# A change to a kernel

A Trainium2 kernel in raw Bass. Each change is traced through the code before it is run; then its result is given, and at the end why.

## The inputs

From the reference program:

~~~python
D_MODEL = 2048
BATCH = 1
SEQ = 256
DEPTH = 2
N_A_LAYERS = max(1, DEPTH // 2)
N_B_LAYERS = DEPTH - N_A_LAYERS
D_SGU = D_MODEL
SGU_CHUNK = 128
SGU_GROUPS = 16
SGU_GROUP_DIM = D_SGU // SGU_GROUPS
HEAD_DIM = 128
N_HEADS = D_MODEL // HEAD_DIM
MOBA_BLOCK = 256
MOBA_TOPK = 3
Q_CHUNK = 8
D_FF = -(-8 * D_MODEL // (3 * 256)) * 256
EPS = 1e-6
kernel_name = "yoco_sgu_moba_hybrid"
_drawn_inputs = setup_inputs
def setup_inputs(seed: int = 0) -> dict:
    key = jax.random.key(seed)
    ks = iter(jax.random.split(key, 32))
    f32 = jnp.float32
    nrm = lambda shape, scale: jax.random.normal(next(ks), shape, f32) * scale
    gain = lambda shape: 1.0 + 0.02 * jax.random.normal(next(ks), shape, f32)
    return {
        "x": jax.random.normal(next(ks), (BATCH, SEQ, D_MODEL), f32),
        "a_norm": gain((N_A_LAYERS, D_MODEL)),
        "a_w_in": nrm((N_A_LAYERS, D_MODEL, 2 * D_SGU), D_MODEL ** -0.5),
        "a_ln_g": gain((N_A_LAYERS, D_SGU)),
        "a_ln_b": nrm((N_A_LAYERS, D_SGU), 0.02),
        "a_w_s": nrm((N_A_LAYERS, SGU_GROUPS, SGU_CHUNK, SGU_CHUNK), SGU_CHUNK ** -0.5),
        "a_b_s": gain((N_A_LAYERS, SGU_GROUPS, SGU_CHUNK)),
        "a_w_out": nrm((N_A_LAYERS, D_SGU, D_MODEL), D_SGU ** -0.5),
        "kv_norm": gain((D_MODEL,)),
        "w_k": nrm((D_MODEL, D_MODEL), D_MODEL ** -0.5),
        "w_v": nrm((D_MODEL, D_MODEL), D_MODEL ** -0.5),
        "k_norm": gain((HEAD_DIM,)),
        "b_norm": gain((N_B_LAYERS, D_MODEL)),
        "b_w_q": nrm((N_B_LAYERS, D_MODEL, D_MODEL), D_MODEL ** -0.5),
        "b_q_norm": gain((N_B_LAYERS, HEAD_DIM)),
        "b_w_o": nrm((N_B_LAYERS, D_MODEL, D_MODEL), D_MODEL ** -0.5),
        "ffn_norm": gain((DEPTH, D_MODEL)),
        "ffn_w_gate": nrm((DEPTH, D_MODEL, D_FF), D_MODEL ** -0.5),
        "ffn_w_up": nrm((DEPTH, D_MODEL, D_FF), D_MODEL ** -0.5),
        "ffn_w_down": nrm((DEPTH, D_FF, D_MODEL), D_FF ** -0.5),
    }
def setup_inputs(seed=0):
    import zlib
    import numpy as np
    out = dict(_drawn_inputs(seed))
    spreads = {}
    factors = {'a_norm': 3.049,
     'a_ln_g': 7.11,
     'a_ln_b': 6.998,
     'a_b_s': 4.636,
     'kv_norm': 8.0,
     'k_norm': 8.0,
     'b_norm': 8.0,
     'b_q_norm': 8.0,
     'ffn_norm': 3.37}
    for name, (base, spread) in spreads.items():
        noise = np.random.default_rng([zlib.crc32(name.encode()), seed]).standard_normal(out[name].shape)
        drawn = base * np.exp(spread * noise) if base else spread * noise
        out[name] = __import__('jax').numpy.asarray(drawn.astype(out[name].dtype))
    for name, factor in factors.items():
        out[name] = (out[name] * factor).astype(out[name].dtype)
    return out
~~~

## The kernel

This version passes the check below. Parts that the changes do not touch are left out, as marked.

~~~python
from contextlib import ExitStack
import concourse.bass as bass
from concourse import mybir
F32 = mybir.dt.float32
F32R = mybir.dt.float32r
ACT = mybir.ActivationFunctionType
ALU = mybir.AluOpType
AX_X = mybir.AxisListType.X
P = 128
CH = 512
HG = 2
RAW = 4
RING = 4
# ... lines 14 to 18 left out
class Tally:
    def __init__(self, engine, sem):
        self.engine, self.sem = engine, sem
        self.base = self.n = self.per = 0
        self.i = None
    def inc(self, instruction):
        instruction.then_inc(self.sem, 1)
        self.n += 1
        return instruction
    def wait(self):
        count = self.base + self.n
        self.engine.wait_ge(self.sem, count if self.i is None else self.i * self.per + count)
    def enter(self, i, per, first=0):
        self.base, self.n = self.base + self.n - first * per, 0
# ... lines 33 to 36 left out
def yoco_kernel(nc, x, a_norm, a_w_in, a_ln_g, a_ln_b, a_w_s, a_b_s, a_w_out, kv_norm, w_k, w_v, k_norm,
                b_norm, b_w_q, b_q_norm, b_w_o, ffn_norm, ffn_w_gate, ffn_w_up, ffn_w_down, out):
    _, S, D = x.shape
    F = ffn_w_gate.shape[2]
    G = a_w_s.shape[1]
    TT = S // P
    KB = D // P
    FB = F // P
    NC = D // CH
    NF = F // CH
    HPC = CH // P
    assert TT == 2 and KB == 16 and NC == 4 and G == KB and HPC == 4 and k_norm.shape[0] == P
    assert a_w_s.shape[2] == P and FB % 4 == 0 and (2 * FB // HG) % RING == 0
    PHASES = [("v", NC, KB), ("u", NC, KB), ("wout", NC, KB), ("gu0", 2 * NF, KB), ("down0", NC, FB),
              ("qkv", 3 * NC, KB), ("wo", NC, KB), ("gu1", 2 * NF, KB), ("down1", NC, FB)]
    hg_before, slot_before = {}, {}
    hg, slots = 0, [0] * RAW
    for name, units, kb in PHASES:
        hg_before[name], slot_before[name] = hg, list(slots)
        hg += units * kb // HG
        per_body = (1 if kb == KB else 2) * kb // (2 * HG)
        for g in range(units * kb // (2 * HG)):
# ... lines 59 to 72 left out
    x_tiles = x[0, :, :].rearrange("(t p) n -> p t n", p=P)
    out_tiles = out[0, :, :].rearrange("(t p) n -> p t n", p=P)
    with ExitStack() as ctx:
        def sb(name, shape, dt, scope=ctx):
            return scope.enter_context(nc.sbuf_tensor(name, shape, dt))
        def sem(name):
            return ctx.enter_context(nc.semaphore(name))
        sb("edge_low", [P, (-FIRST % LINE) // 4], F32)
        raw = sb("raw", [P, RAW, 2 * HG, CH], F32)
        w_hi = sb("w_hi", [P, RING, HG, CH], F32R)
        w_lo = sb("w_lo", [P, RING, HG, CH], F32R)
        a_hi = sb("a_hi", [P, KB, S], F32R)
        a_lo = sb("a_lo", [P, KB, S], F32R)
        res = sb("res", [P, TT, D], F32)
        stage = sb("stage", [P, TT, CH], F32)
        ident = sb("ident", [P, P], F32)
        junk_b = sb("junk_b", [P, CH], mybir.dt.bfloat16)
        gains = sb("gains", [P, 6 * KB], F32)
        head_gain = sb("head_gain", [P, 2], F32)
# ... lines 92 to 103 left out
        A_NORM, KV_NORM, B_NORM, FFN0, FFN1, B_S = (n * KB for n in range(6))
        with ExitStack() as part:
            g_hi = sb("g_hi", [P, KB, S], F32R, part)
            g_lo = sb("g_lo", [P, KB, S], F32R, part)
# ... lines 108 to 111 left out
            u_nat = sb("u_nat", [P, TT, CH], F32, part)
        with ExitStack() as part:
            w_s_nat = sb("w_s_nat", [P, G, P], F32, part)
            junk_a = sb("junk_a", [P, D], F32, part)
            rows = sb("rows", [5 * KB, P], F32, part)
            a_row = sb("a_row", [KB, P], F32, part)
        with ExitStack() as part:
            h_hi = sb("h_hi", [P, FB, S], F32R, part)
            h_lo = sb("h_lo", [P, FB, S], F32R, part)
        with ExitStack() as part:
            o_hi = sb("o_hi", [P, KB, S], F32R, part)
            o_lo = sb("o_lo", [P, KB, S], F32R, part)
            val = sb("val", [P, TT, D], F32, part)
            k_nat = sb("k_nat", [P, TT, HPC, P], F32, part)
            q_nat = sb("q_nat", [P, TT, HPC, P], F32, part)
            kT = sb("kT", [P, HPC, S], F32, part)
            qT = sb("qT", [P, HPC, S], F32, part)
            sq_nat = sb("sq_nat", [P, TT, HPC, P], F32, part)
            mask = sb("mask", [P, 3, P], F32, part)
            score = sb("score", [P, 3, P], F32, part)
            prob = sb("prob", [P, 3, P], F32, part)
# ... lines 133 to 139 stand in the diff
        w_used = sem("w_used")
        staged = sem("staged")
        transposed = sem("transposed")
        lhs_hi = sem("lhs_hi")
        lhs_lo = sem("lhs_lo")
        res_saved = sem("res_saved")
        x_landed = [sem(f"x_landed{c}") for c in range(NC)]
# ... lines 147 to 152 stand in the diff
        sums_ready = sem("sums_ready")
        ms_ready = sem("ms_ready")
        rstd_ready = sem("rstd_ready")
        wsT_done, wsT_ready = sem("wsT_done"), sem("wsT_ready")
        v_ready, mv_ready, ln_rstd_ready, ln_done = sem("v_ready"), sem("mv_ready"), sem("ln_rstd_ready"), sem("ln_done")
        u_ready, mixed = sem("u_ready"), sem("mixed")
        silu_ready = sem("silu_ready")
        val_ready = sem("val_ready")
        kq_raw, kq_squared, kq_ss, kq_rs = sem("kq_raw"), sem("kq_squared"), sem("kq_ss"), sem("kq_rs")
        kq_normed, kq_transposed, kq_ready = sem("kq_normed"), sem("kq_transposed"), sem("kq_ready")
        scored, maxed, exped = sem("scored"), sem("maxed"), sem("exped")
        probT_done, probT_ready, pv_done, head_out = sem("probT_done"), sem("probT_ready"), sem("pv_done"), sem("head_out")
        pool_step, act_step, dve_step = sem("pool_step"), sem("act_step"), sem("dve_step")
        stored = sem("stored")
        block = ctx.enter_context(nc.Block())
        @block.sync
        def _(sp):
            def load(slot, src, prev_hg):
                if prev_hg is not None:
                    sp.wait_ge(lo_split, prev_hg)
                sp.dma_start(raw[:, slot, :, :], src).then_inc(raw_landed[slot], 16)
            def load_unit(w, col, hg0, after_down=False):
                for j in range(KB // 4):
                    back = 2 if after_down and j < 2 else 6
                    load(j, w[:, 4 * j:4 * j + 4, bass.ds(col, CH)], hg0 + 2 * j - back)
            sp.dma_start(a_row[:, :], a_norm[0, :].rearrange("(k p) -> k p", p=P)).then_inc(a_row_landed, 16)
# ... lines 179 to 186 stand in the diff
                load(j, w_in_v[:, 4 * j:4 * j + 4, 0:CH], None)
            with sp.Fori(1, NC) as i:
                load_unit(w_in_v, i * CH, i * 8)
            with sp.Fori(0, NC) as i:
                load_unit(w_in_u, i * CH, i * 8 + hg_before["u"])
            with sp.Fori(0, NC) as i:
                load_unit(w_out_k, i * CH, i * 8 + hg_before["wout"])
            def gate_up(layer):
                base = hg_before[f"gu{layer}"]
                with sp.Fori(0, NF) as i:
                    load_unit(w_gate_k[layer], i * CH, i * 16 + base)
                    load_unit(w_up_k[layer], i * CH, i * 16 + (base + 8))
            def down(layer):
                base = hg_before[f"down{layer}"]
                per = FB // 4
                for c0 in range(0, NC, 2):
                    for g in range(2 * per):
                        hg0 = base + c0 * FB // HG + 2 * g
# ... lines 205 to 207 left out
                        load(g % RAW, w_down_k[layer][:, k:k + 4, c * CH:(c + 1) * CH], hg0 - back)
# ... lines 209 to 214 left out
            with sp.Fori(1, NC) as i:
                load_unit(w_v_k, i * CH, i * 24 + base)
                load_unit(w_k_k, i * CH, i * 24 + (base + 8))
                load_unit(w_q_k, i * CH, i * 24 + (base + 16))
            for n, (c, g) in enumerate(WO_FIRST):
                load(n % RAW, w_o_k[:, 4 * g:4 * g + 4, c * CH:(c + 1) * CH], hg_before["wo"] + 2 * n - 6)
            with sp.Fori(2, NC) as i:
                load_unit(w_o_k, i * CH, i * 8 + hg_before["wo"])
            gate_up(1)
            down(1)
            for c in range(NC):
                sp.wait_ge(staged, batches["out"] + c + 1 - NC)
                sp.dma_start(out_tiles[:, :, c * CH:(c + 1) * CH], res[:, :, c * CH:(c + 1) * CH])\
                    .then_inc(stored, 16)
            sp.wait_ge(stored, 16 * NC)
        @block.gpsimd
        def _(pool):
            step = Tally(pool, pool_step)
            step.inc(nc.gpsimd.memset(ident[:, :], 0.0))
            step.inc(nc.gpsimd.memset(power[:, :], -0.5))
# ... lines 235 to 240 stand in the diff
                nc.gpsimd.tensor_tensor(dst, dst, power[:, 0:dst.shape[1]], ALU.pow).then_inc(done, 1)
            def norm(n):
                pool.wait_ge(ms_ready, n + 1)
                inverse_root(rstd[:, n, :], rstd[:, n, :], 1.0 / D, EPS, rstd_ready)
            norm(0)
            pool.dma_start(w_s_nat[:, :, :], a_w_s[0, :, :, :].rearrange("g t s -> t g s")).then_inc(ws_landed, 16)
            pool.dma_start(ln_gain[:, :], a_ln_g[0, :].partition_broadcast(P)).then_inc(ln_landed, 16)
            pool.dma_start(ln_bias[:, :], a_ln_b[0, :].partition_broadcast(P)).then_inc(ln_landed, 16)
            pool.wait_ge(ws_landed, 16)
            nc.gpsimd.affine_select(out=w_s_nat[:, :, :], in_=w_s_nat[:, :, :], compare_op=ALU.is_ge, fill=0.0,
                                    base=0, pattern=[[0, G], [-1, P]], channel_multiplier=1).then_inc(ws_masked, 1)
            pool.wait_ge(mv_ready, 1)
# ... lines 253 to 260 left out
            def head_norms(i):
                for n, (scale, eps) in enumerate(((1.0 / P, EPS), (1.0, EPS * P))):
                    pool.wait_ge(kq_ss, i * 2 + (n + 1))
                    src = head_ss[:, n, :, :].rearrange("p t h -> p (t h)")
                    dst = head_rs[:, n, :, :].rearrange("p t h -> p (t h)")
                    inverse_root(dst, src, scale, eps, kq_rs)
            for i in range(NC):
                head_norms(i)
            norm(3)
        @block.scalar
        def _(act):
            step = Tally(act, act_step)
            slot_n = list(slot_before["v"])
# ... lines 274 to 281 stand in the diff
                src = raw[:, raw_slot, (j % 2) * HG:(j % 2 + 1) * HG, :]
                dst = w_hi[:, j % RING, :, :]
                if gain is None:
                    nc.scalar.activation(dst, src, ACT.Copy).then_inc(hi_split, 1)
                    return
                for k in range(HG):
                    kb = HG * (j % (KB // HG)) + k
                    ins = nc.scalar.activation(dst[:, k, :], src[:, k, :], ACT.Copy,
                                               scale=gains[:, gain + kb:gain + kb + 1])
                ins.then_inc(hi_split, 1)
            def unit(m0, counts, hooks, j0=0, n=KB // HG, gain=None):
                for j in range(n):
# ... lines 294 to 302 left out
            def lhs_hi_part(b, hi, kb, gain=None, banks=tr):
                act.wait_ge(transposed, b + 1)
                for j in range(2):
                    if gain is None:
                        dst = hi[:, bass.ds(kb + 2 * j, 2), :].rearrange("p k s -> p (k s)")
                        ins = nc.scalar.activation(dst, banks[j][:, :], ACT.Copy)
                    else:
                        for k in range(2):
                            kk = kb + 2 * j + k
                            ins = nc.scalar.activation(hi[:, kk, :], banks[j][:, k * S:(k + 1) * S], ACT.Copy,
                                                       scale=gains[:, gain + kk:gain + kk + 1])
                ins.then_inc(lhs_hi, 1)
            def save_chunk(n, c, b):
                act.wait_ge(staged, b + 1 - NC)
                nc.scalar.activation(res[:, :, c * CH:(c + 1) * CH], stage[:, :, :], ACT.Copy)
                step.inc(nc.scalar.activation(junk_b[:, :], stage[:, 0, :], ACT.Square,
                                              accum_out=sums[:, n, 0, c:c + 1]))
# ... lines 320 to 343 stand in the diff
                act.wait_ge(w_used, hg_before["v"] + 8 * (c + 1))
                act.wait_ge(rstd_ready, 1)
                for t in range(TT):
                    ins = nc.scalar.activation(v_nat[:, t, c * CH:(c + 1) * CH], acc[c % 2][t][:, :],
                                               ACT.Gelu_apprx_tanh, scale=rstd[:, 0, t:t + 1])
                ins.then_inc(v_ready, 1)
            def x_squares(t):
                if t:
                    step.wait()
# ... lines 353 to 368 stand in the diff
                else:
                    hooks = {3: [lambda c=c: read_v(c - 1)]}
                unit(hg_before["v"] + 8 * c, landed(NC, n=c), hooks)
            advance(NC)
            def take_wsT():
                act.wait_ge(wsT_done, 1)
                for n, bank in enumerate((tr[0], tr[1], acc[2][0], acc[2][1])):
                    ins = nc.scalar.activation(w_sT[:, 4 * n:4 * n + 4, :].rearrange("p g s -> p (g s)"),
                                               bank[:, :], ACT.Copy)
                ins.then_inc(wsT_ready, 1)
            def read_u(c):
                act.wait_ge(w_used, hg_before["u"] + 8 * (c + 1))
                if c:
                    act.wait_ge(staged, c)
                for t in range(TT):
                    ins = nc.scalar.activation(u_nat[:, t, :], acc[c % 2][t][:, :],
                                               ACT.Gelu_apprx_tanh, scale=rstd[:, 0, t:t + 1])
# ... lines 386 to 392 left out
            for c in range(NC):
                hooks = {3: [lambda c=c: save_chunk(1, c - 1, batches["x1"] + c - 1) if c else read_u(NC - 1)],
                         7: [lambda c=c: lhs_hi_part(batches["x1"] + c - 1, a_hi, HPC * (c - 1), FFN0) if c
# ... lines 396 to 398 left out
            def gate_up(layer, norm, last_save, last_lhs):
                base, b0 = hg_before[f"gu{layer}"], batches[f"h{layer}"]
                def read_gate(i):
# ... lines 402 to 404 left out
                    for t in range(TT):
                        ins = nc.scalar.activation(stage[:, t, :], acc[0][t][:, :], ACT.Silu,
                                                   scale=rstd[:, norm, t:t + 1])
                    ins.then_inc(silu_ready, 1)
                def body(i, first):
                    n = 0 if first else 2
                    gate_hooks = {3: [last_save] if first else [],
                                  7: [last_lhs] if first else
                                  [lambda: lhs_hi_part(i + (b0 - 1), h_hi, i * HPC - HPC)]}
                    ii = None if first else i
# ... lines 415 to 420 left out
            gate_up(0, 1, lambda: save_chunk(1, NC - 1, batches["x1"] + NC - 1),
                    lambda: lhs_hi_part(batches["x1"] + NC - 1, a_hi, HPC * (NC - 1), FFN0))
            def down(layer):
                base, b0 = hg_before[f"down{layer}"], batches["x2"]
                n = FB // HG
                for c in range(NC):
# ... lines 427 to 438 left out
                    elif layer == 0:
                        hooks = {3: [lambda c=c: save_chunk(2, c - 1, b0 + c - 1)],
                                 7: [lambda c=c: lhs_hi_part(b0 + c - 1, a_hi, HPC * (c - 1))]}
# ... lines 442 to 446 left out
            def read_val(i):
                act.wait_ge(w_used, i * 24 + (base + 8))
                act.wait_ge(rstd_ready, 3)
                for t in range(TT):
                    ins = nc.scalar.activation(val[:, t, bass.ds(i * CH, CH)], acc[0][t][:, :], ACT.Copy,
                                               scale=rstd[:, 2, t:t + 1])
                ins.then_inc(val_ready, 1)
            def read_kq(i, n):
                act.wait_ge(w_used, i * 24 + (base + 16 + 8 * n))
                dst = (k_nat, q_nat)[n]
                for t in range(TT):
                    ins = nc.scalar.activation(dst[:, t, :, :].rearrange("p h d -> p (h d)"), acc[1 + n][t][:, :],
                                               ACT.Copy, scale=rstd[:, 2, t:t + 1])
                ins.then_inc(kq_raw, 1)
                act.wait_ge(kq_raw, i * 2 + (n + 1))
                if n == 0:
                    if not isinstance(i, int):
# ... lines 464 to 469 left out
            def take_kqT(i, n):
                act.wait_ge(kq_transposed, i * 2 + (n + 1))
                dst = (kT, qT)[n]
                for j in range(2):
                    ins = nc.scalar.activation(dst[:, 2 * j:2 * j + 2, :].rearrange("p h s -> p (h s)"),
                                               tr[j][:, :], ACT.Copy, scale=head_gain[:, n:n + 1])
                ins.then_inc(kq_ready, 1)
            def exps(i, h):
                act.wait_ge(maxed, i * HPC + (h + 1))
                for t, (a, b) in enumerate(((0, 1), (1, 3))):
# ... lines 480 to 483 left out
            def take_probT(i, h):
                act.wait_ge(probT_done, i * HPC + (h + 1))
                nc.scalar.activation(probT[:, :, :].rearrange("p n s -> p (n s)"), tr[1][:, 0:3 * P], ACT.Copy)\
# ... lines 487 to 496 left out
            def qkv_body(i, first):
                ii = None if first else i
                hooks = {} if first else attention_hooks(i - 1)
                hooks[3] = [lambda: save_chunk(2, NC - 1, batches["x2"] + NC - 1)] if first else [lambda: read_kq(i - 1, 1)]
                if first:
                    hooks[7] = [lambda: lhs_hi_part(batches["x2"] + NC - 1, a_hi, HPC * (NC - 1))]
                    act.wait_ge(hgain_landed, 32)
                hooks[11] = [lambda: read_val(i)] + hooks.get(11, [])
                hooks[19] = hooks.get(19, []) + [lambda: read_kq(i, 0)]
                for n, gain in enumerate((KV_NORM, KV_NORM, B_NORM)):
# ... lines 507 to 518 left out
            unit(hg_before["wo"], [16 * (slot_n[n % RAW] + n // RAW + 1) for n in range(len(WO_FIRST))], hooks, n=16)
            def x3(c):
                return [lambda: save_chunk(3, c, batches["x3"] + c)]
            def x3_hi(c):
                return [lambda: lhs_hi_part(batches["x3"] + c, a_hi, HPC * c, FFN1)]
            unit(hg_before["wo"] + 16, landed(NC, n=2), {1: x3(0), 7: x3_hi(0) + x3(1)})
            unit(hg_before["wo"] + 24, landed(NC, n=3), {3: x3_hi(1) + x3(2), 7: x3_hi(2)})
            advance(NC)
            gate_up(1, 3, lambda: save_chunk(3, NC - 1, batches["x3"] + NC - 1),
                    lambda: lhs_hi_part(batches["x3"] + NC - 1, a_hi, HPC * (NC - 1), FFN1))
            down(1)
        @block.vector
# ... lines 531 to 536 stand in the diff
                if gain is None:
                    nc.vector.tensor_tensor(lo, src, hi, ALU.subtract).then_inc(lo_split, 1)
                    return
                for k in range(HG):
                    kb = HG * (j % (KB // HG)) + k
                    ins = nc.vector.scalar_tensor_tensor(
                        out=lo[:, k, :], in0=src[:, k, :], scalar=gains[:, gain + kb:gain + kb + 1],
                        in1=hi[:, k, :], op0=ALU.mult, op1=ALU.subtract)
                ins.then_inc(lo_split, 1)
            def unit(m0, hooks, j0=0, n=KB // HG, gain=None):
                for j in range(n):
                    split(m0 + j, j0 + j, gain)
                    for work in hooks.get(j, ()):
                        work()
            def lhs_lo_part(b, hi, lo, kb, gain=None, banks=tr):
                dve.wait_ge(lhs_hi, b + 1)
                for j in range(2):
                    if gain is None:
                        h = hi[:, bass.ds(kb + 2 * j, 2), :].rearrange("p k s -> p (k s)").bitcast(F32)
                        dst = lo[:, bass.ds(kb + 2 * j, 2), :].rearrange("p k s -> p (k s)")
                        ins = nc.vector.tensor_tensor(dst, banks[j][:, :], h, ALU.subtract)
                    else:
                        for k in range(2):
                            kk = kb + 2 * j + k
                            ins = nc.vector.scalar_tensor_tensor(
                                out=lo[:, kk, :], in0=banks[j][:, k * S:(k + 1) * S],
                                scalar=gains[:, gain + kk:gain + kk + 1], in1=hi[:, kk, :].bitcast(F32),
                                op0=ALU.mult, op1=ALU.subtract)
                ins.then_inc(lhs_lo, 1)
            def add_residual(phase, n_hg, c, b, saved, in_place=False, done=None):
# ... lines 567 to 571 left out
                for t in range(TT):
                    old = res[:, t, c * CH:(c + 1) * CH]
                    ins = nc.vector.tensor_tensor(old if in_place else stage[:, t, :], acc[c % 2][t][:, :], old,
# ... lines 575 to 580 left out
            def x_lo_part(c):
                lhs_lo_part(c, a_hi, a_lo, HPC * c, A_NORM, x_banks[c])
# ... lines 583 to 585 left out
            def v_stats(c):
                dve.wait_ge(v_ready, c + 1)
                for t in range(TT):
                    step.inc(nc.vector.bn_stats(ln_stats[:, t, c, :], v_nat[:, t, c * CH:(c + 1) * CH]))
# ... lines 590 to 594 left out
            def layer_norm(c):
                dve.wait_ge(ln_rstd_ready, 1)
                dve.wait_ge(ln_landed, 32)
                part = slice(c * CH, (c + 1) * CH)
                for t in range(TT):
                    step.inc(nc.vector.tensor_scalar(v_nat[:, t, part], v_nat[:, t, part], ln_mv[:, t, 0:1],
                                                     ln_rstd[:, t:t + 1], ALU.subtract, ALU.mult))
                step.wait()
                for t in range(TT):
                    step.inc(nc.vector.tensor_tensor(v_nat[:, t, part], v_nat[:, t, part], ln_gain[:, part], ALU.mult))
                step.wait()
                for t in range(TT):
                    ins = nc.vector.tensor_tensor(v_nat[:, t, part], v_nat[:, t, part], ln_bias[:, part], ALU.add)
                ins.then_inc(ln_done, 1)
            def gate(c):
                dve.wait_ge(mixed, c + 1)
                dve.wait_ge(u_ready, c + 1)
                dve.wait_ge(transposed, batches["gated"] + c)
                for t in range(TT):
                    for g in range(HPC):
                        cols = slice(g * P, (g + 1) * P)
                        col = B_S + HPC * c + g
                        ins = nc.vector.scalar_tensor_tensor(
# ... lines 618 to 637 stand in the diff
                    hooks = {5: [lambda c=c: v_stats(c - 1)]}
                unit(hg_before["v"] + 8 * c, hooks)
            dve.wait_ge(gains_ready, 2)
            for c in range(NC):
                if c == 0:
                    hooks = {5: [lambda: v_stats(NC - 1)], 7: [lambda: layer_norm(0)]}
                else:
                    hooks = {5: [lambda c=c: layer_norm(c)],
                             7: [lambda c=c: gate(c - 1),
                                 lambda c=c: lhs_lo_part(batches["gated"] + c - 1, g_hi, g_lo, HPC * (c - 1))]}
                unit(hg_before["u"] + 8 * c, hooks)
            for c in range(NC):
# ... lines 650 to 652 left out
                else:
                    hooks = {3: [lambda c=c: add_residual("wout", 8, c - 1, batches["x1"] + c - 1, c - 1)],
                             7: [lambda c=c: lhs_lo_part(batches["x1"] + c - 1, a_hi, a_lo, HPC * (c - 1), FFN0)]}
                unit(hg_before["wout"] + 8 * c, hooks)
            def gate_up(layer, norm, first_hooks):
                base, b0 = hg_before[f"gu{layer}"], batches[f"h{layer}"]
                def hidden(i, u_end):
                    dve.wait_ge(w_used, u_end)
                    dve.wait_ge(silu_ready, i + (NF * layer + 1))
                    for t in range(TT):
                        ins = nc.vector.scalar_tensor_tensor(
                            out=stage[:, t, :], in0=acc[1][t][:, :], scalar=rstd[:, norm, t:t + 1],
                            in1=stage[:, t, :], op0=ALU.mult, op1=ALU.mult)
                    ins.then_inc(staged, 1)
                def body(i, first):
                    hooks = first_hooks if first else {
# ... lines 669 to 676 left out
            def down(layer, hidden):
                base = hg_before[f"down{layer}"]
                n = FB // HG
                for c in range(NC):
# ... lines 681 to 684 left out
                    elif layer == 0:
                        hooks = {3: [lambda c=c: add_residual("down0", n, c - 1, batches["x2"] + c - 1, NC + c - 1)],
                                 7: [lambda c=c: lhs_lo_part(batches["x2"] + c - 1, a_hi, a_lo, HPC * (c - 1))]}
# ... lines 688 to 690 left out
            hidden = gate_up(0, 1, {
                3: [lambda: add_residual("wout", 8, NC - 1, batches["x1"] + NC - 1, NC - 1)],
                7: [lambda: total_squares(1, NC),
                    lambda: lhs_lo_part(batches["x1"] + NC - 1, a_hi, a_lo, HPC * (NC - 1), FFN0)]})
# ... lines 695 to 700 left out
            def norm_heads(i, n):
# ... lines 702 to 704 left out
                nc.vector.tensor_tensor(nat, nat, rs, ALU.mult).then_inc(kq_normed, 1)
            def maxima(i, h):
                dve.wait_ge(scored, i * HPC + (h + 1))
                step.inc(nc.vector.tensor_tensor(score[:, :, :].rearrange("p n s -> p (n s)"), tr[0][:, 0:3 * P],
                                                 mask[:, :, :].rearrange("p n s -> p (n s)"), ALU.add))
                step.wait()
                for t, (a, b) in enumerate(((0, 1), (1, 3))):
# ... lines 712 to 714 left out
            def head_output(i, h):
# ... lines 716 to 722 left out
                for t in range(TT):
                    ins = nc.vector.tensor_scalar(stage[:, t, h * P:(h + 1) * P], tr[1][:, t * P:(t + 1) * P],
                                                  row_inv[:, t:t + 1], None, ALU.mult)
# ... lines 726 to 736 left out
            def qkv_body(i, first):
                if first:
                    hooks = {3: [lambda: add_residual("down0", FB // HG, NC - 1, last_x2, 2 * NC - 1)],
                             7: [lambda: total_squares(2, 2 * NC),
                                 lambda: lhs_lo_part(last_x2, a_hi, a_lo, HPC * (NC - 1))]}
# ... lines 742 to 745 left out
                for n, gain in enumerate((KV_NORM, KV_NORM, B_NORM)):
# ... lines 747 to 750 left out
            with dve.Fori(1, NC) as i:
                step.enter(i, 2 * HPC, first=1)
# ... lines 753 to 762 left out
                done = 14 if c == 0 else None
                return [lambda: add_residual("wo", 8, c, batches["x3"] + c, 2 * NC + c, done=done)]
            def x3_lo(c):
                return [lambda: lhs_lo_part(batches["x3"] + c, a_hi, a_lo, HPC * c, FFN1)]
            unit(hg_before["wo"] + 16, {1: x3(0), 7: x3_lo(0) + x3(1)})
            unit(hg_before["wo"] + 24, {3: x3_lo(1) + x3(2), 7: x3_lo(2)})
            hidden = gate_up(1, 3, {
                3: [lambda: add_residual("wo", 8, NC - 1, batches["x3"] + NC - 1, 3 * NC - 1)],
                7: [lambda: total_squares(3, 3 * NC),
                    lambda: lhs_lo_part(batches["x3"] + NC - 1, a_hi, a_lo, HPC * (NC - 1), FFN1)]})
            down(1, hidden)
            add_residual("down1", FB // HG, NC - 1, 0, 0, in_place=True)
# ... lines 775 to 783 stand in the diff
                                         start=kb == 0, stop=False)
                        nc.tensor.matmul(acc[s][t][:, :], hi[:, kb, tok], w_lo[:, slot, k, :],
                                         start=False, stop=False)
                        ins = nc.tensor.matmul(acc[s][t][:, :], lo[:, kb, tok], w_hi[:, slot, k, :],
                                               start=False, stop=kb == HG * n - 1)
                ins.then_inc(w_used, 1)
            def unit(m0, hi, lo, s, hooks={}, lhs_waits={}, j0=0, n=KB // HG):
                for j in range(n):
                    if j in lhs_waits:
                        pe.wait_ge(lhs_lo, lhs_waits[j])
                    half_group(m0 + j, hi, lo, s, j, (j0 + j) % RING, n)
                    for work in hooks.get(j, ()):
                        work()
            def transpose_batch(b, src=None, banks=tr):
                if src is None:
                    pe.wait_ge(staged, b + 1 - NC)
                    pe.wait_ge(lhs_lo, b)
                for j in range(2):
                    for k in range(2):
                        for t in range(TT):
                            blk = slice((2 * j + k) * P, (2 * j + k + 1) * P)
                            from_ = stage[:, t, blk] if src is None else src[:, t, blk]
                            ins = nc.tensor.transpose(banks[j][:, k * S + t * P:k * S + (t + 1) * P], from_, ident[:, :])
                ins.then_inc(transposed, 1)
            pe.wait_ge(ident_ready, 1)
            for n in range(4):
# ... lines 810 to 839 stand in the diff
                for s in range(2):
                    pe.wait_ge(v_ready, i * 2 + (s - 1))
                    unit(i * 16 + (hg_before["v"] + 8 * s), a_hi, a_lo, s)
            pe.wait_ge(ws_masked, 1)
            pe.wait_ge(gains_ready, 2)
            for n, bank in enumerate((tr[0], tr[1], acc[2][0], acc[2][1])):
                for g in range(4):
                    ins = nc.tensor.transpose(bank[:, g * P:(g + 1) * P], w_s_nat[:, 4 * n + g, :], ident[:, :])
            ins.then_inc(wsT_done, 1)
            def mix(c):
                pe.wait_ge(ln_done, c + 1)
                if c == 0:
                    pe.wait_ge(wsT_ready, 1)
                pe.wait_ge(lhs_lo, batches["gated"] + c)
                for t in range(TT):
                    for g in range(HPC):
                        gg = HPC * c + g
                        ins = nc.tensor.matmul(tr[t][:, g * P:(g + 1) * P], w_sT[:, gg, :],
# ... lines 858 to 861 left out
            for c in range(NC):
# ... lines 863 to 866 left out
                unit(hg_before["u"] + 8 * c, a_hi, a_lo, c % 2, gated_hooks(c - 1) if c else {})
# ... lines 868 to 877 left out
            def gate_up(layer):
                base, b0 = hg_before[f"gu{layer}"], batches[f"h{layer}"]
                with pe.Fori(0, NF) as i:
                    pe.wait_ge(staged, i + (b0 - 1 - NC))
                    unit(i * 16 + base, a_hi, a_lo, 0, {3: [lambda: transpose_batch(i + (b0 - 1))]}, {0: b0 - 1, 6: b0})
                    pe.wait_ge(staged, i + (b0 - NC))
                    unit(i * 16 + (base + 8), a_hi, a_lo, 1)
                    pe.wait_ge(silu_ready, i + (NF * layer + 1))
            def down(layer):
                base, n = hg_before[f"down{layer}"], FB // HG
# ... lines 888 to 899 left out
            def transpose_heads(i, n):
                pe.wait_ge(kq_normed, i * 2 + (n + 1))
                if n == 0:
                    pe.wait_ge(lhs_lo, i + batches["o"])
# ... lines 904 to 906 left out
                for h in range(HPC):
                    for t in range(TT):
                        at = h % 2 * S + t * P
                        ins = nc.tensor.transpose(tr[h // 2][:, at:at + P], nat[:, t, h, :], ident[:, :])
                ins.then_inc(kq_transposed, 1)
            def scores(i, h):
# ... lines 913 to 916 left out
                nc.tensor.matmul(tr[0][:, 0:P], qT[:, h, 0:P], kT[:, h, 0:P], start=True, stop=True)
                nc.tensor.matmul(tr[0][:, P:3 * P], qT[:, h, P:2 * P], kT[:, h, 0:2 * P],
                                 start=True, stop=True).then_inc(scored, 1)
            def transpose_probs(i, h):
# ... lines 921 to 923 left out
                for n in range(3):
                    ins = nc.tensor.transpose(tr[1][:, n * P:(n + 1) * P], prob[:, n, :], ident[:, :])
                ins.then_inc(probT_done, 1)
            def values(i, h):
# ... lines 928 to 930 left out
                v = [val[:, t, bass.ds(i * CH + h * P, P)] for t in range(TT)]
                nc.tensor.matmul(tr[1][:, 0:P], probT[:, 0, :], v[0], start=True, stop=True)
                nc.tensor.matmul(tr[1][:, P:2 * P], probT[:, 1, :], v[0], start=True, stop=False)
                nc.tensor.matmul(tr[1][:, P:2 * P], probT[:, 2, :], v[1], start=False, stop=True).then_inc(pv_done, 1)
# ... lines 935 to 943 left out
            def qkv_body(i, hooks, lhs_waits):
                for n in range(3):
                    if not isinstance(i, int):
# ... lines 947 to 950 left out
                    elif n < 2:
                        pe.wait_ge(staged, batches["x2"] + 3 + n - NC)
                    unit(i * 24 + (base + 8 * n), a_hi, a_lo, n,
# ... lines 954 to 965 left out
            pe.wait_ge(lhs_lo, batches["o"] + g)
            pe.wait_ge(val_ready, NC)
            pe.wait_ge(kq_raw, 2 * NC - 1)
            for n, (c, kg) in enumerate(WO_FIRST):
                if kg == 3 and c == 0:
                    pe.wait_ge(lhs_lo, batches["o"] + NC)
                for j in range(2):
                    half_group(hg_before["wo"] + 2 * n + j, o_hi, o_lo, c, 2 * kg + j, (2 * n + j) % RING, KB // HG)
# ... lines 974 to 983 left out
_INS = ["x", "a_norm", "a_w_in", "a_ln_g", "a_ln_b", "a_w_s", "a_b_s", "a_w_out", "kv_norm", "w_k", "w_v", "k_norm",
        "b_norm", "b_w_q", "b_q_norm", "b_w_o", "ffn_norm", "ffn_w_gate", "ffn_w_up", "ffn_w_down"]
# ... lines 986 to 1001 left out
~~~

## The check

Each version is built for the chip and then run in the instruction-level simulator with its race detector on. The run must end, and the outputs must be finite and agree with the reference within bounds. A version can fail by a data race, a semaphore race, a deadlock, NaN or inf, wrong values, a read of memory that it has not written, or a refusal by the build. The simulator fills memory that was never written with NaN and refuses most reads of bytes that still belong to an earlier tile.

## Change 1, to the kernel above

~~~diff
--- before.py
+++ after.py
@@ -133,7 +133,9 @@
             probT = sb("probT", [P, 3, P], F32, part)
         acc = [[ctx.enter_context(nc.psum_tensor(f"acc{s}_{t}", [P, CH], F32)) for t in range(TT)] for s in range(3)]
         tr = [ctx.enter_context(nc.psum_tensor(f"tr{j}", [P, CH], F32)) for j in range(2)]
-        x_banks = [tr, acc[2], acc[1], tr]
+        x_banks = [None, acc[2], acc[1], tr]
+        def x0_bank(kk):
+            return (tr[0][:, 0:S], tr[1][:, 0:S], acc[1][0][:, 0:S], acc[1][0][:, S:2 * S])[kk]
         raw_landed = [sem(f"raw_landed{s}") for s in range(RAW)]
         hi_split = sem("hi_split")
         lo_split = sem("lo_split")
@@ -147,6 +149,7 @@
         rows_landed, ws_landed, ln_landed = sem("rows_landed"), sem("ws_landed"), sem("ln_landed")
         a_row_landed, first_landed = sem("a_row_landed"), sem("first_landed")
         x0_transposed, x0_hi, x0_lo = sem("x0_transposed"), sem("x0_hi"), sem("x0_lo")
+        first_hi, first_lo, x0_landed = sem("first_hi"), sem("first_lo"), sem("x0_landed")
         hgain_landed = sem("hgain_landed")
         ident_ready, mask_ready, ws_masked = sem("ident_ready"), sem("mask_ready"), sem("ws_masked")
         rows_transposed, gains_ready = sem("rows_transposed"), sem("gains_ready")
@@ -179,8 +182,10 @@
             def load_x(c):
                 sp.dma_start(res[:, :, c * CH:(c + 1) * CH], x_tiles[:, :, c * CH:(c + 1) * CH])\
                     .then_inc(x_landed[c], 16)
-            load_x(0)
+            half = slice(0, CH // 2), slice(CH // 2, CH)
+            sp.dma_start(res[:, :, half[0]], x_tiles[:, :, half[0]]).then_inc(x0_landed, 16)
             sp.dma_start(raw[:, 0, 0:HG, :], w_in_v[:, 0:HG, 0:CH]).then_inc(first_landed, 16)
+            sp.dma_start(res[:, :, half[1]], x_tiles[:, :, half[1]]).then_inc(x_landed[0], 16)
             sp.dma_start(raw[:, 0, HG:2 * HG, :], w_in_v[:, HG:2 * HG, 0:CH]).then_inc(raw_landed[0], 16)
             for j in range(1, NC):
                 load_x(j)
@@ -235,6 +240,11 @@
             step.wait()
             nc.gpsimd.affine_select(out=ident[:, :], in_=ident[:, :], compare_op=ALU.not_equal, fill=1.0,
                                     base=0, pattern=[[-1, P]], channel_multiplier=1).then_inc(ident_ready, 1)
+            for n, v in enumerate((kv_norm, b_norm[0, :], ffn_norm[0, :], ffn_norm[1, :])):
+                pool.dma_start(rows[n * KB:(n + 1) * KB, :], v.rearrange("(k p) -> k p", p=P)).then_inc(rows_landed, 16)
+            pool.dma_start(rows[4 * KB:5 * KB, :], a_b_s[0, :, :]).then_inc(rows_landed, 16)
+            pool.dma_start(head_gain[:, 0:1], k_norm.rearrange("(p a) -> p a", a=1)).then_inc(hgain_landed, 16)
+            pool.dma_start(head_gain[:, 1:2], b_q_norm[0, :].rearrange("(p a) -> p a", a=1)).then_inc(hgain_landed, 16)
             def inverse_root(dst, src, scale, eps, done):
                 step.inc(nc.gpsimd.tensor_scalar(dst, src, scale, eps, ALU.mult, ALU.add))
                 step.wait()
@@ -274,8 +284,9 @@
             def split(m, j, slot_count=None, gain=None):
                 raw_slot = j // 2 % RAW
                 if isinstance(m, int) and m == 0:
-                    act.wait_ge(first_landed, 16)
-                elif j % 2 == 0 or isinstance(m, int) and m == 1:
+                    first_split()
+                    return
+                if j % 2 == 0 or isinstance(m, int) and m == 1:
                     act.wait_ge(raw_landed[raw_slot], slot_count)
                 if not (isinstance(m, int) and m < RING):
                     act.wait_ge(w_used, m - (RING - 1))
@@ -320,24 +331,27 @@
                 step.wait()
                 nc.scalar.activation(junk_b[:, :], stage[:, 1, :], ACT.Square,
                                      accum_out=sums[:, n, 1, c:c + 1]).then_inc(res_saved, 1)
-            for n, v in enumerate((kv_norm, b_norm[0, :], ffn_norm[0, :], ffn_norm[1, :])):
-                act.dma_start(rows[n * KB:(n + 1) * KB, :], v.rearrange("(k p) -> k p", p=P)).then_inc(rows_landed, 16)
-            act.dma_start(rows[4 * KB:5 * KB, :], a_b_s[0, :, :]).then_inc(rows_landed, 16)
-            act.dma_start(head_gain[:, 0:1], k_norm.rearrange("(p a) -> p a", a=1)).then_inc(hgain_landed, 16)
-            act.dma_start(head_gain[:, 1:2], b_q_norm[0, :].rearrange("(p a) -> p a", a=1)).then_inc(hgain_landed, 16)
             act.wait_ge(rows_transposed, 1)
             nc.scalar.activation(gains[:, 0:KB], acc[0][0][:, 0:KB], ACT.Copy).then_inc(gains_ready, 1)
             act.wait_ge(gains_ready, 1)
             def other_gains():
                 act.wait_ge(rows_transposed, 2)
                 nc.scalar.activation(gains[:, KB:6 * KB], acc[2][0][:, 0:5 * KB], ACT.Copy).then_inc(gains_ready, 1)
-            def x0_hi_half(j):
-                act.wait_ge(x0_transposed if j == 0 else transposed, 1)
-                for k in range(2):
-                    kk = 2 * j + k
-                    ins = nc.scalar.activation(a_hi[:, kk, :], x_banks[0][j][:, k * S:(k + 1) * S], ACT.Copy,
-                                               scale=gains[:, A_NORM + kk:A_NORM + kk + 1])
-                ins.then_inc(x0_hi if j == 0 else lhs_hi, 1)
+            def x0_hi_row(kk):
+                act.wait_ge(x0_transposed if kk < 2 else transposed, 1)
+                ins = nc.scalar.activation(a_hi[:, kk, :], x0_bank(kk), ACT.Copy,
+                                           scale=gains[:, A_NORM + kk:A_NORM + kk + 1])
+                if kk < 2:
+                    ins.then_inc(x0_hi, 1)
+                elif kk == HPC - 1:
+                    ins.then_inc(lhs_hi, 1)
+            def first_split():
+                for k in range(HG):
+                    x0_hi_row(k)
+                    if k == 0:
+                        act.wait_ge(first_landed, 16)
+                    nc.scalar.activation(w_hi[:, 0, k, :], raw[:, 0, k, :], ACT.Copy)\
+                        .then_inc(first_hi if k < HG - 1 else hi_split, 1)
             def x_hi_part(c):
                 lhs_hi_part(c, a_hi, HPC * c, A_NORM, x_banks[c])
             def read_v(c):
@@ -353,16 +367,16 @@
                 else:
                     for c in range(NC):
                         act.wait_ge(x_landed[c], 16)
+                    act.wait_ge(x0_landed, 16)
                 ins = nc.scalar.activation(junk_a[:, :], res[:, t, :], ACT.Square, accum_out=sums[:, 0, t, 0:1])
                 if t < TT - 1:
                     step.inc(ins)
                 else:
                     ins.then_inc(sums_ready, 1)
-            x0_hi_half(0)
             for c in range(NC):
                 if c == 0:
-                    hooks = {0: [lambda: x0_hi_half(1)], 1: [lambda: x_hi_part(1)], 3: [lambda: x_hi_part(2)],
-                             5: [lambda: x_hi_part(3)]}
+                    hooks = {0: [lambda: x0_hi_row(2), lambda: x0_hi_row(3)], 2: [lambda: x_hi_part(1)],
+                             3: [lambda: x_hi_part(2)], 5: [lambda: x_hi_part(3)]}
                 elif c == 1:
                     hooks = {0: [lambda: x_squares(0)], 2: [lambda: x_squares(1)], 4: [lambda: read_v(0)],
                              6: [other_gains]}
@@ -531,6 +545,9 @@
         def _(dve):
             step = Tally(dve, dve_step)
             def split(m, j, gain=None):
+                if isinstance(m, int) and m == 0:
+                    first_split()
+                    return
                 dve.wait_ge(hi_split, m + 1)
                 src = raw[:, j // 2 % RAW, (j % 2) * HG:(j % 2 + 1) * HG, :]
                 hi, lo = w_hi[:, j % RING, :, :].bitcast(F32), w_lo[:, j % RING, :, :]
@@ -618,20 +635,26 @@
                             out=stage[:, t, cols], in0=tr[t][:, cols], scalar=gains[:, col:col + 1],
                             in1=u_nat[:, t, cols], op0=ALU.add, op1=ALU.mult)
                 ins.then_inc(staged, 1)
-            def x0_lo_half(j):
-                dve.wait_ge(x0_hi if j == 0 else lhs_hi, 1)
-                for k in range(2):
-                    kk = 2 * j + k
-                    ins = nc.vector.scalar_tensor_tensor(
-                        out=a_lo[:, kk, :], in0=x_banks[0][j][:, k * S:(k + 1) * S],
-                        scalar=gains[:, A_NORM + kk:A_NORM + kk + 1], in1=a_hi[:, kk, :].bitcast(F32),
-                        op0=ALU.mult, op1=ALU.subtract)
-                ins.then_inc(x0_lo if j == 0 else lhs_lo, 1)
-            x0_lo_half(0)
+            def x0_lo_row(kk):
+                dve.wait_ge(x0_hi if kk < 2 else lhs_hi, kk + 1 if kk < 2 else 1)
+                ins = nc.vector.scalar_tensor_tensor(
+                    out=a_lo[:, kk, :], in0=x0_bank(kk),
+                    scalar=gains[:, A_NORM + kk:A_NORM + kk + 1], in1=a_hi[:, kk, :].bitcast(F32),
+                    op0=ALU.mult, op1=ALU.subtract)
+                if kk < 2:
+                    ins.then_inc(x0_lo, 1)
+                elif kk == HPC - 1:
+                    ins.then_inc(lhs_lo, 1)
+            def first_split():
+                for k in range(HG):
+                    x0_lo_row(k)
+                    dve.wait_ge(first_hi if k < HG - 1 else hi_split, 1)
+                    nc.vector.tensor_tensor(w_lo[:, 0, k, :], raw[:, 0, k, :], w_hi[:, 0, k, :].bitcast(F32),
+                                            ALU.subtract).then_inc(first_lo if k < HG - 1 else lo_split, 1)
             for c in range(NC):
                 if c == 0:
-                    hooks = {0: [lambda: x0_lo_half(1)], 1: [lambda: x_lo_part(1)], 3: [lambda: x_lo_part(2)],
-                             5: [lambda: x_lo_part(3)]}
+                    hooks = {0: [lambda: x0_lo_row(2), lambda: x0_lo_row(3)], 2: [lambda: x_lo_part(1)],
+                             3: [lambda: x_lo_part(2)], 5: [lambda: x_lo_part(3)]}
                 elif c == 1:
                     hooks = {3: [x_squares], 6: [lambda: v_stats(0)]}
                 else:
@@ -775,9 +798,14 @@
         @block.tensor
         def _(pe):
             def half_group(m, hi, lo, s, j, slot, n):
-                pe.wait_ge(lo_split, m + 1)
+                first = isinstance(m, int) and m == 0
+                if not first:
+                    pe.wait_ge(lo_split, m + 1)
                 for k in range(HG):
                     kb = HG * j + k
+                    if first:
+                        pe.wait_ge(x0_lo, k + 1)
+                        pe.wait_ge(first_lo if k < HG - 1 else lo_split, 1)
                     for t in range(TT):
                         tok = slice(t * P, (t + 1) * P)
                         nc.tensor.matmul(acc[s][t][:, :], hi[:, kb, tok], w_hi[:, slot, k, :],
@@ -810,30 +838,27 @@
                 nc.tensor.matmul(acc[0][1][:, 0:P], ident[:, :], ident[:, :], start=True, stop=True)
             pe.wait_ge(a_row_landed, 16)
             nc.tensor.transpose(acc[0][0][:, 0:KB], a_row[:, :], ident[0:KB, 0:KB]).then_inc(rows_transposed, 1)
-            for n in range(6):
+            for n in range(3):
                 nc.tensor.matmul(acc[0][1][:, 0:P], ident[:, :], ident[:, :], start=True, stop=True)
             def transpose_x(c):
                 pe.wait_ge(x_landed[c], 16)
-                if c == NC - 1:
+                if c > 1:
                     pe.wait_ge(lhs_lo, 1)
                 transpose_batch(c, res[:, :, c * CH:(c + 1) * CH], x_banks[c])
             def other_rows():
                 pe.wait_ge(rows_landed, 5 * 16)
                 nc.tensor.transpose(acc[2][0][:, 0:5 * KB], rows[:, :], ident[0:5 * KB, 0:5 * KB])\
                     .then_inc(rows_transposed, 1)
-            pe.wait_ge(x_landed[0], 16)
             for j in range(2):
+                pe.wait_ge(x0_landed if j == 0 else x_landed[0], 16)
                 for k in range(2):
                     for t in range(TT):
-                        ins = nc.tensor.transpose(x_banks[0][j][:, k * S + t * P:k * S + (t + 1) * P],
+                        ins = nc.tensor.transpose(x0_bank(2 * j + k)[:, t * P:(t + 1) * P],
                                                   res[:, t, (2 * j + k) * P:(2 * j + k + 1) * P], ident[:, :])
                 ins.then_inc(x0_transposed if j == 0 else transposed, 1)
-            for n in range(4):
-                nc.tensor.matmul(acc[0][1][:, 0:P], ident[:, :], ident[:, :], start=True, stop=True)
             pe.wait_ge(gains_ready, 1)
-            pe.wait_ge(x0_lo, 1)
             unit(hg_before["v"], a_hi, a_lo, 0,
-                 {0: [lambda: transpose_x(1)], 2: [lambda: transpose_x(2)], 4: [lambda: transpose_x(3)]},
+                 {0: [lambda: transpose_x(1)], 1: [lambda: transpose_x(2)], 3: [lambda: transpose_x(3)]},
                  {1: 1, 2: 2, 4: 3, 6: 4})
             unit(hg_before["v"] + 8, a_hi, a_lo, 1, {1: [other_rows]})
             with pe.Fori(1, NC // 2) as i:
~~~

### Trace

1. Hunks in order.
 - `x_banks[0]` becomes None. `x0_bank(kk)` gives tr[0] columns 0:256, tr[1] 0:256, acc[1][0] 0:256 and acc[1][0] 256:512.
 - Semaphores `first_hi`, `first_lo` and `x0_landed` are added.
 - SP: x chunk 0 is loaded as two 256-column halves, on `x0_landed` and `x_landed[0]`.
 - Pool: five `rows` loads and two `head_gain` loads now come from this queue; the ACT copies go.
 - ACT: `split` for m=0 calls `first_split`; `x0_hi_row` replaces `x0_hi_half`; `x_squares` waits on `x0_landed`; x_hi_part(1) moves from hook 1 to hook 2.
 - DVE: the mirror of that, with `x0_lo_row` and `first_split`.
 - PE: `half_group` m=0 waits per k; fewer warm-up matmuls; `transpose_x` waits on `lhs_lo` for c>1; hooks 2 and 4 become 1 and 3.

2. Names and operands. ACT, DVE and PE use `x0_bank` only with kk 0 to 3. `transpose_x`, `x_hi_part` and `x_lo_part` run with c=1..3, so the None entry is not reached in printed lines. `first_split` is defined after `split` but before the first `unit` call in both engine bodies, so the closure resolves. Re-slicing `x0_bank(2 * j + k)[:, t * P:(t + 1) * P]` stays within 256 columns. The new operations read PSUM and SBUF on ACT and DVE; each DVE instruction has at most one PSUM tensor. In w_lo = raw − w_hi all SBUF operands start at partition 0, so the quadrant warning for two SBUF inputs does not apply.

3. Who reads the first half of x chunk 0 without its new semaphore? PE: `pe.wait_ge(x0_landed if j == 0 else x_landed[0], 16)`. For j=0 the blocks are columns 0:128 and 128:256, exactly half[0]; for j=1 columns 256:512, half[1]. ACT squares read whole rows and wait on all four `x_landed` plus `x0_landed`. Later users of res chunk 0 on DVE (`add_residual`) come after w_used counts from PE, which itself waited on both. The DVE `x_squares` body is left out. Each semaphore gets one DMA of 16, so no partial count can be mistaken.

4. The `rows` and `head_gain` DMAs on Pool. Each is F32 to F32 into SBUF, with no cast or transpose. PE waits `rows_landed, 5 * 16`, the sum of all five, and ACT waits `hgain_landed, 32`, the sum of both; only full totals are used, so the Trainium skill's DMA warning about intermediate values on a shared semaphore is not met. The queue position is before norm(0), so nothing the loads need is behind a wait that depends on them. The removed ACT loads had no ACT wait before them.

5. ACT for the first half-group. Gains are written, and `act.wait_ge(gains_ready, 1)` precedes all use as scale. k=0: wait x0_transposed 1, write a_hi[0], x0_hi=1; wait first_landed 16; write w_hi[0,0], first_hi=1. k=1: a_hi[1], x0_hi=2; w_hi[0,1], hi_split=1. The raw bytes are rows 0 and 1 of slot 0, which are the `0:HG` load. For m=1 the condition `m == 1` still waits raw_landed[0]. hi_split is incremented once per half-group, so m+1 counts hold.

6. DVE for it. Row 0 waits x0_hi 1, writes a_lo[0], x0_lo=1; waits first_hi 1, writes w_lo[0,0], first_lo=1. Row 1 waits x0_hi 2, x0_lo=2; waits hi_split 1, writes w_lo[0,1], lo_split=1. raw having landed comes through ACT's wait before first_hi. SP reloads slot 0 at lo_split 8−6=2, after both DVE reads and, through first_hi and hi_split, after both ACT reads.

7. PE for it. k=0 waits x0_lo 1 and first_lo 1: covers a_hi[0], a_lo[0], w_hi[0,0] and w_lo[0,0]. k=1 waits x0_lo 2 and lo_split 1: covers the second set. m=1 takes lo_split 2 and `lhs_waits` {1: 1}, which covers rows 2 and 3 of a_hi and a_lo. Does any block read rows without cover? j=2 reads rows 4 and 5 with lhs_lo 2; j=4 reads 8 and 9 with 3; j=6 reads 12 and 13 with 4. All are covered.

8. PSUM banks. The eight tensors are 2 KiB each, one bank apiece. While PE transposes j=1 into acc[1][0], ACT may read tr[0]: a different bank. ACT reads tr[1] for row 1 while DVE reads tr[0] for row 0: different banks, since rows 0 and 1 were separated. DVE may still read tr[1] for row 1 while ACT reads acc[1][0]: different. Do ACT and DVE collide on acc[1][0], which holds rows 2 and 3? DVE waits `lhs_hi` 1, incremented by ACT's row 3, the last ACT read of that bank; it holds row 2 too because the Trainium skill's PSUM page calls ScalarE a strict FIFO queue. The gap closes.

9. Reuse of those banks. transpose_x(1) writes acc[2], first used here. transpose_x(2) writes acc[1], where rows 2 and 3 sat: `if c > 1: pe.wait_ge(lhs_lo, 1)`, and lhs_lo 1 is DVE's row 3 read, following row 2. transpose_x(3) writes tr after that same wait; DVE read rows 0 and 1 earlier in its queue, and ACT's reads precede through x0_hi. The second unit's writes to acc[1] come after lhs_lo 4. acc[0][0] is overwritten after `pe.wait_ge(gains_ready, 1)`, the ACT read. The three remaining warm-ups go to acc[0][1], not read by anyone then. Each first product in acc has `start=kb == 0`, so bits left by transposes are cleared.

10. Could the moved hooks stall? PE: group 0, transposed=2; group 1 needs lhs_lo 1, then transposed=3; group 2 needs lhs_lo 2; group 3, then transposed=4; group 4 needs lhs_lo 3; group 6 needs 4. ACT: split 0, rows 2 and 3 (transposed 1, given before the unit), splits 1 and 2, x_hi_part(1) needs transposed 2, given after group 0. Split 3, x_hi_part(2) needs 3, given after group 1, whose lo_split 2 is already out. Split 4 waits w_used 1, split 5 w_used 2, then x_hi_part(3) needs 4, given after group 3. Group 3 needs lo_split 4, which DVE gives after x_lo_part(1), needing lhs_hi 2 from ACT hook 2. No cycle appears. The ACT and DVE hook dispatch order is partly left out for ACT; DVE's printed loop runs the hook after the split, and the trace above assumes the same for ACT.

11. Counts across units: lhs_hi and lhs_lo still rise once for chunk 0, transposed once, x0_transposed once; later batch numbers keep their meaning. Values are the same products in the same k order.

12. Weighing: no fault was found. The riskiest new access is transpose_x(2) writing acc[1][0] over rows 2 and 3, closed by `pe.wait_ge(lhs_lo, 1)` under `if c > 1`. The remaining doubt is in left-out lines. The forecast is a pass.

Verdict before the run: it passes the check (chance of passing: 90 in 100).

### Result

The version passed the check. It also gave the right result on a Trainium2 chip.

## Why change 1 passed

A near version failed with a semaphore race:

~~~text
SemaphoreRace: PE (I-3943) waits for semaphore $112 x_landed0 >= 16, which can be met by SP (I-53) (incremented it to 16) and also by SP (I-55) (incremented it to 32): on hardware the wait may pass after either.
~~~

From that version to this one (the hunks that bear on the fault; 4 others are left out):

~~~diff
--- before.py
+++ after.py
@@ -148,5 +150,5 @@
         a_row_landed, first_landed = sem("a_row_landed"), sem("first_landed")
         x0_transposed, x0_hi, x0_lo = sem("x0_transposed"), sem("x0_hi"), sem("x0_lo")
-        first_hi, first_lo = sem("first_hi"), sem("first_lo")
+        first_hi, first_lo, x0_landed = sem("first_hi"), sem("first_lo"), sem("x0_landed")
         hgain_landed = sem("hgain_landed")
         ident_ready, mask_ready, ws_masked = sem("ident_ready"), sem("mask_ready"), sem("ws_masked")
@@ -182,5 +184,5 @@
                     .then_inc(x_landed[c], 16)
             half = slice(0, CH // 2), slice(CH // 2, CH)
-            sp.dma_start(res[:, :, half[0]], x_tiles[:, :, half[0]]).then_inc(x_landed[0], 16)
+            sp.dma_start(res[:, :, half[0]], x_tiles[:, :, half[0]]).then_inc(x0_landed, 16)
             sp.dma_start(raw[:, 0, 0:HG, :], w_in_v[:, 0:HG, 0:CH]).then_inc(first_landed, 16)
             sp.dma_start(res[:, :, half[1]], x_tiles[:, :, half[1]]).then_inc(x_landed[0], 16)
@@ -365,5 +367,6 @@
                 else:
                     for c in range(NC):
-                        act.wait_ge(x_landed[c], 16 if c else 32)
+                        act.wait_ge(x_landed[c], 16)
+                    act.wait_ge(x0_landed, 16)
                 ins = nc.scalar.activation(junk_a[:, :], res[:, t, :], ACT.Square, accum_out=sums[:, 0, t, 0:1])
                 if t < TT - 1:
@@ -848,8 +851,8 @@
                     .then_inc(rows_transposed, 1)
             for j in range(2):
-                pe.wait_ge(x_landed[0], 16 * (j + 1))
+                pe.wait_ge(x0_landed if j == 0 else x_landed[0], 16)
                 for k in range(2):
                     for t in range(TT):
-                        ins = nc.tensor.transpose(x_banks[0][j][:, k * S + t * P:k * S + (t + 1) * P],
+                        ins = nc.tensor.transpose(x0_bank(2 * j + k)[:, t * P:(t + 1) * P],
                                                   res[:, t, (2 * j + k) * P:(2 * j + k + 1) * P], ident[:, :])
                 ins.then_inc(x0_transposed if j == 0 else transposed, 1)
~~~

The likeliest break is splitting x chunk 0 into two DMAs while PE starts on the first half alone. This version gives the halves separate semaphores: `sp.dma_start(res[:, :, half[0]], x_tiles[:, :, half[0]]).then_inc(x0_landed, 16)`, with half[1] on `x_landed[0]`. PE's `pe.wait_ge(x0_landed if j == 0 else x_landed[0], 16)` can then be met only by the half it transposes.

The near version put both halves on `x_landed[0]` and waited `16 * (j + 1)`. The message says the wait for 16 can be met by SP I-53 or SP I-55. The rule is in the message and in the DMA page. Up to 16 engines finish independently, so increments from two DMAs in flight can mix, and 16 need not mean the first half landed. PE could then transpose old bytes.

`x_squares` needs both halves, so it adds `act.wait_ge(x0_landed, 16)`.

The finer hand-over also holds in PSUM. `x0_bank` gives rows 0 and 1 to tr[0] and tr[1], so ACT on row 1 and DVE on row 0 use different banks. Rows 2 and 3 share acc[1][0], but DVE waits `lhs_hi`, raised after ACT's row 3. `if c > 1` makes PE wait for `lhs_lo` before overwriting that bank.

The trace in hindsight. The forecast was right. Step 3 decided it: one DMA of 16 per semaphore, with each PE half waiting on its own, which is exactly what the near version lacked. Steps 8 and 9 close the PSUM risks. Recounted, step 9 is short by four: besides its three warm-ups after the `a_row` transpose, the four before it, under `for n in range(4):`, also remain; they too write only acc[0][1], so its conclusion stands. Step 10 assumed ACT's hook order, since that part of `unit` is left out, and step 3 left the DVE `x_squares` body unseen. The pass does not show those lines, but the simulator found no fault in them for this build. The same version also gave the right result on a chip. The ranking in step 12 named the acc[1][0] overwrite as riskiest, whereas the near run failed at the split load; step 3 had already closed that place.

To carry over. When one DMA is split so that a consumer can start on the first part, check that the wait for one part cannot be met by the increments of another part in flight, as with a semaphore for each, and that every reader of the whole is ordered after all the parts.
